# A change to a kernel

A Trainium2 kernel in Tile. Each change is traced through the code before it is run; then its result is given, and at the end why.

## The reference

~~~python
import numpy as np
def setup_inputs():
    n = 32
    c = 128
    h = 256
    w = 256
    return {'x': np.random.randn(n, c, h, w).astype(np.float32), 'kernel_size': 2, 'stride': 2}
def reference(x: np.ndarray, kernel_size: int, stride: int) -> np.ndarray:
    n, c, h, w = x.shape
    h_out = (h - kernel_size) // stride + 1
    w_out = (w - kernel_size) // stride + 1
    output = np.zeros((n, c, h_out, w_out), dtype=np.float32)
    for i in range(h_out):
        for j in range(w_out):
            h_start = i * stride
            w_start = j * stride
            window = x[:, :, h_start:h_start + kernel_size, w_start:w_start + kernel_size].copy()
            output[:, :, i, j] = np.mean(window, axis=(2, 3))
    return output
import numpy as _np_drawn
_drawn = setup_inputs
def setup_inputs():
    _np_drawn.random.seed(216353527)
    return _drawn()
~~~

## The kernel

This version passes the check below.

~~~python
from contextlib import ExitStack
import concourse.bass as bass
import concourse.tile as tile
from concourse import bass_utils, mybir
from concourse._compat import with_exitstack
@with_exitstack
def kernel_body(
    ctx: ExitStack,
    tc: tile.TileContext,
    x: bass.AP,
    kernel_size: bass.AP,
    stride: bass.AP,
    out: bass.AP,
):
    nc = tc.nc
    P = nc.NUM_PARTITIONS
    n, c, h, w = x.shape
    k = int(kernel_size)
    s = int(stride)
    h_out = (h - k) // s + 1
    w_out = (w - k) // s + 1
    R = n * c * h_out
    units = R // P if R % P == 0 else 0
    if k == 2 and s == 2 and h % 2 == 0 and w == 256 and units >= 1024:
        _pool_2x2(ctx, tc, x, out, units)
    else:
        _generic_pool(ctx, tc, x, out, k, s, n, c, h, w, h_out, w_out)
TILE = 32
def _pool_2x2(ctx, tc, x, out, units):
    nc = tc.nc
    P = nc.NUM_PARTITIONS
    f32 = mybir.dt.float32
    w = x.shape[3]
    w_out = w // 2
    sp, act, dve = nc.sync, nc.scalar, nc.vector
    xv = x.rearrange("n c (ho a) w -> (n c ho) (a w)", a=2)
    ov = out.rearrange("n c ho wo -> (n c ho) wo")
    in_pool = ctx.enter_context(tc.tile_pool(name="inp", bufs=2))
    out_pool = ctx.enter_context(tc.tile_pool(name="outp", bufs=3))
    ins = [in_pool.tile([P, TILE, 2 * w], f32, name="in_tile") for _ in range(2)]
    res = [out_pool.tile([P, TILE, w_out], f32, name="res") for _ in range(3)]
    def sem(name):
        return ctx.enter_context(nc.semaphore(name))
    loaded, free, stored = [[sem(f"{n}{b}") for b in range(2)] for n in ("loaded", "free", "stored")]
    halfway, summed, scaled, held, tail = [sem(n) for n in ("halfway", "summed", "scaled", "held", "tail")]
    def take(engine, sem, n=1):
        engine.wait_ge(sem, n)
        engine.sem_inc(sem, -n)
    def block(r0, g):
        rows = slice(r0, r0 + g * P)
        return xv[rows].rearrange("(p g) f -> p g f", p=P), ov[rows].rearrange("(p g) f -> p g f", p=P)
    whole, rest = divmod(units - 1, TILE)
    rest += 1
    xt = xv[0:whole * TILE * P].rearrange("(t p g) f -> t p g f", p=P, g=TILE)
    ot = ov[0:whole * TILE * P].rearrange("(t p g) f -> t p g f", p=P, g=TILE)
    parts, a = [], 0
    while a < rest:
        b = rest if rest - a <= 4 else a + (rest - a) // 2
        parts.append((a, b, sem(f"part{len(parts)}")))
        a = b
    def load(t, b):
        sp.dma_start(out=ins[b], in_=xt[t]).then_inc(loaded[b], 16)
    def sums(it, dst):
        dve.tensor_add(out=it[:, :, 0:w], in0=it[:, :, 0:w], in1=it[:, :, w:]).then_inc(halfway)
        take(dve, halfway)
        dve.tensor_add(out=dst, in0=it[:, :, 0:w:2], in1=it[:, :, 1:w:2]).then_inc(summed)
    def tile_sums(b):
        take(dve, stored[b], 16)
        take(dve, loaded[b], 16)
        sums(ins[b], res[b])
    def scale(dst, done=scaled):
        act.mul(out=dst, in_=dst, mul=0.25).then_inc(done)
    def scale_store(t, b, landed):
        take(act, summed)
        act.sem_inc(free[b])
        scale(res[b])
        take(act, scaled)
        act.dma_start(out=ot[t], in_=res[b]).then_inc(landed, 16)
    with tc.tile_critical():
        load(0, 0)
        load(1, 1)
        pairs = (whole - 2) // 2
        with sp.Fori(2, 2 + 2 * pairs, 2) as i:
            for b in range(2):
                take(sp, free[b])
                load(i + b, b)
        for t in range(2 + 2 * pairs, whole):
            take(sp, free[t % 2])
            load(t, t % 2)
        take(sp, free[whole % 2])
        it, dst = ins[whole % 2], res[2]
        for a, b, part in parts:
            sp.dma_start(out=it[:, a:b], in_=block((whole * TILE + a) * P, b - a)[0]).then_inc(part, 16)
        take(sp, held)
        sp.dma_start(out=ot[whole - 1], in_=res[(whole - 1) % 2]).then_inc(tail, 16)
        for b in range(2):
            dve.sem_inc(stored[b], 16)
        with dve.Fori(0, whole // 2):
            for b in range(2):
                tile_sums(b)
        if whole % 2:
            tile_sums(0)
        for a, b, part in parts:
            take(dve, part, 16)
            sums(it[:, a:b], dst[:, a:b])
        scale_store(0, 0, stored[0])
        pairs = (whole - 3) // 2
        with act.Fori(1, 1 + 2 * pairs, 2) as i:
            for b in (1, 0):
                scale_store(i + 1 - b, b, stored[b])
        for t in range(1 + 2 * pairs, whole - 1):
            scale_store(t, t % 2, stored[t % 2] if t < whole - 2 else tail)
        take(act, summed)
        scale(res[(whole - 1) % 2], held)
        for a, b, _ in parts:
            take(act, summed)
            scale(dst[:, a:b])
            take(act, scaled)
            act.dma_start(out=block((whole * TILE + a) * P, b - a)[1], in_=dst[:, a:b]).then_inc(tail, 16)
        take(sp, tail, 16 * (len(parts) + 2))
def _generic_pool(ctx, tc, x, out, k, s, n, c, h, w, h_out, w_out):
    nc = tc.nc
    P = nc.NUM_PARTITIONS
    planes = n * c
    xp = x.rearrange("n c h w -> (n c) h w")
    op = out.rearrange("n c ho wo -> (n c) ho wo")
    if h_out <= 0 or w_out <= 0 or planes == 0:
        return
    max_in_bytes_per_part = 48 * 1024
    def rows_for(bi):
        return (bi - 1) * s + k
    BI = 1
    while BI < h_out and rows_for(BI + 1) * w * 4 <= max_in_bytes_per_part:
        BI += 1
    inv = 1.0 / float(k * k)
    pool = ctx.enter_context(tc.tile_pool(name="gen", bufs=2))
    for p0 in range(0, planes, P):
        pn = min(P, planes - p0)
        for i0 in range(0, h_out, BI):
            bi = min(BI, h_out - i0)
            rows_needed = rows_for(bi)
            in_t = pool.tile([P, rows_for(BI), w], mybir.dt.float32, name="g_in")
            nc.sync.dma_start(
                out=in_t[:pn, :rows_needed, :],
                in_=xp[p0 : p0 + pn, i0 * s : i0 * s + rows_needed, :],
            )
            acc = pool.tile([P, BI, w_out], mybir.dt.float32, name="g_acc")
            first = True
            for di in range(k):
                for dj in range(k):
                    src = in_t[
                        :pn,
                        di : di + (bi - 1) * s + 1 : s,
                        dj : dj + (w_out - 1) * s + 1 : s,
                    ]
                    if first:
                        nc.vector.tensor_copy(out=acc[:pn, :bi, :], in_=src)
                        first = False
                    else:
                        nc.vector.tensor_add(
                            out=acc[:pn, :bi, :], in0=acc[:pn, :bi, :], in1=src
                        )
            nc.scalar.mul(out=acc[:pn, :bi, :], in_=acc[:pn, :bi, :], mul=inv)
            nc.scalar.dma_start(
                out=op[p0 : p0 + pn, i0 : i0 + bi, :], in_=acc[:pn, :bi, :]
            )
_INS = ['x', 'kernel_size', 'stride']
_OUTS = [((32, 128, 128, 128), 'float32')]
_NUMBERS = {'kernel_size': 2, 'stride': 2}
def kernel(**inputs):
    import numpy as _np
    import concourse.bacc as _bacc
    import concourse.tile as _tile
    from concourse import mybir as _mybir
    from concourse.bass_utils import run_bass_kernel_spmd as _run
    nc = _bacc.Bacc("TRN2", target_bir_lowering=False, num_devices=1)
    arrays, args = {}, []
    for name in _INS:
        if name in _NUMBERS:
            args.append(_NUMBERS[name])
            continue
        a = _np.ascontiguousarray(inputs[name])
        if a.dtype.kind in "iu":
            a = a.astype(_np.int64)
        arrays[f"in_{name}_dram"] = a
        args.append(nc.dram_tensor(f"in_{name}_dram", a.shape, _mybir.dt.from_np(a.dtype), kind="ExternalInput").ap())
    for i, (shape, dtype) in enumerate(_OUTS):
        dt = _mybir.dt.from_np(_np.dtype(dtype))
        args.append(nc.dram_tensor(f"out_{i}_dram", shape, dt, kind="ExternalOutput").ap())
    with _tile.TileContext(nc) as tc:
        kernel_body(tc, *args)
    r = _run(nc, [arrays], core_ids=[0])
    got = tuple(r.results[0][f"out_{i}_dram"] for i in range(len(_OUTS)))
    return got[0]
~~~

## The check

Each version is built for the chip and then run in the instruction-level simulator with its race detector on. The run must end, and the outputs must be finite and agree with the reference within bounds. A version can fail by a data race, a semaphore race, a deadlock, NaN or inf, wrong values, a read of memory that it has not written, or a refusal by the build. The simulator fills memory that was never written with NaN and refuses most reads of bytes that still belong to an earlier tile. Tile gives a tile its slot at its first write; tiles of one tag take their slots in the order in which the code first writes them, while other ready work may be reordered; a deadlock over slots is found when the kernel is built.

## Change 1, to the kernel above

~~~diff
--- before.py
+++ after.py
@@ -41,8 +41,11 @@
     res = [out_pool.tile([P, TILE, w_out], f32, name="res") for _ in range(3)]
     def sem(name):
         return ctx.enter_context(nc.semaphore(name))
+    first = sem("first")
     loaded, free, stored = [[sem(f"{n}{b}") for b in range(2)] for n in ("loaded", "free", "stored")]
-    halfway, summed, scaled, held, tail = [sem(n) for n in ("halfway", "summed", "scaled", "held", "tail")]
+    halfway, summed, scaled, held, ended, tail = [
+        sem(n) for n in ("halfway", "summed", "scaled", "held", "ended", "tail")
+    ]
     def take(engine, sem, n=1):
         engine.wait_ge(sem, n)
         engine.sem_inc(sem, -n)
@@ -77,7 +80,8 @@
         take(act, scaled)
         act.dma_start(out=ot[t], in_=res[b]).then_inc(landed, 16)
     with tc.tile_critical():
-        load(0, 0)
+        for p in (slice(0, P, 4), slice(1, P, 2), slice(2, P, 4)):
+            sp.dma_start(out=ins[0][p], in_=xt[0][p]).then_inc(first, 16)
         load(1, 1)
         pairs = (whole - 2) // 2
         with sp.Fori(2, 2 + 2 * pairs, 2) as i:
@@ -95,6 +99,8 @@
         sp.dma_start(out=ot[whole - 1], in_=res[(whole - 1) % 2]).then_inc(tail, 16)
         for b in range(2):
             dve.sem_inc(stored[b], 16)
+        take(dve, first, 48)
+        dve.sem_inc(loaded[0], 16)
         with dve.Fori(0, whole // 2):
             for b in range(2):
                 tile_sums(b)
@@ -114,10 +120,18 @@
         scale(res[(whole - 1) % 2], held)
         for a, b, _ in parts:
             take(act, summed)
-            scale(dst[:, a:b])
-            take(act, scaled)
-            act.dma_start(out=block((whole * TILE + a) * P, b - a)[1], in_=dst[:, a:b]).then_inc(tail, 16)
-        take(sp, tail, 16 * (len(parts) + 2))
+            to = block((whole * TILE + a) * P, b - a)[1]
+            if b < rest:
+                scale(dst[:, a:b])
+                take(act, scaled)
+                act.dma_start(out=to, in_=dst[:, a:b]).then_inc(tail, 16)
+            else:
+                scale(dst[:, a:b], ended)
+                for k, engine in enumerate((act, sp)):
+                    engine.wait_ge(ended, 1)
+                    engine.dma_start(out=to[k::2], in_=dst[k::2, a:b]).then_inc(tail, 16)
+        take(sp, tail, 16 * (len(parts) + 3))
+        sp.sem_inc(ended, -1)
 def _generic_pool(ctx, tc, x, out, k, s, n, c, h, w, h_out, w_out):
     nc = tc.nc
     P = nc.NUM_PARTITIONS
~~~

### Trace

1. The diff, hunk by hunk.
   - Semaphores: `first` and `ended` are new; no pool, tag or shape changes.
   - Head load: `load(0, 0)` becomes three `sp.dma_start` calls on partition-strided slices of `ins[0]` and `xt[0]`, each adding 16 to `first`.
   - DVE preamble: `take(dve, first, 48)`, then `dve.sem_inc(loaded[0], 16)`.
   - Tail: the last part is scaled onto `ended`, then stored as even partitions from `act` and odd partitions from `sp`, each adding 16 to `tail`.
   - Close: the `tail` wait uses `len(parts) + 3`, and `sp.sem_inc(ended, -1)` is added.

2. Sizes. R = 32·128·128 = 524288, so units = 4096. `divmod(4095, 32)` gives 127 and 31, so whole = 127 and rest = 32. The parts are (0,16), (16,24), (24,28) and (28,32), which is four. Only (28,32) has `b == rest`, so exactly one part takes the new branch. SBUF growth is nil. There are two new semaphores, 17 in all in this function, while the Trainium skill gives 256 per core in its overview.

3. Do the three slices cover tile 0? `slice(0, P, 4)` is 0, 4, ..., 124, 32 partitions. `slice(1, P, 2)` is every odd partition, 64 of them. `slice(2, P, 4)` is 2, 6, ..., 126, 32 of them. The sum is 128, with no partition named twice. Source and destination carry the same slice, so partition p receives `xt[0][p]`. No byte of `ins[0]` is left unwritten, and the three concurrent writes are disjoint.

4. Is a stepped partition slice an operand the DMA may have? The pattern for the first slice is dim 0 stepping four rows with count 32, followed by steps inside the row. The Trainium skill's DMA page says the generator takes the partition from dim 0 and warns about later dims that step whole partitions; here only dim 0 does. The exact-one-row rule on the SBUF page is for compute engines. No compute operand in the diff is stepped by partition: `scale(dst[:, a:b], ended)` covers all 128 rows. The warned form is absent. The skill does not say more on a dim 0 step above one for a DMA.

5. Can `take(dve, first, 48)` pass early? Three DMAs add 16 each and nothing else adds to `first`, so 48 is reachable only when all three have landed fully. Partial counts from different DMAs, against which the Trainium skill's DMA page warns, cannot make 48 without all of them. The take then subtracts 48 and leaves zero. Since the wait stands on DVE ahead of the loop, the first `tensor_add` over `ins[0]` is ordered after all three writes.

6. The credit `dve.sem_inc(loaded[0], 16)`: can it meet a real load's increment? In the first trip, `tile_sums(0)` takes `stored[0]` (seeded with 16), then `loaded[0]` at 16, leaving 0. The next increment of `loaded[0]` comes from `load(2, 0)`, which SP issues after `take(sp, free[0])`. `free[0]` is raised by ACT after `take(act, summed)`, and `summed` is raised by DVE's second add, which follows the `loaded[0]` take. So load 2 begins only after the credit was consumed, and its writes to `ins[0]` also follow the three first loads and the sums through the same chain.
   - Trip i = 2: load 2 adds 16 and DVE takes it in its second loop trip.
   - Middle trip: each load waits for its own `free[b]`, as with `loaded[1]`, which the diff does not touch.
   - Last: tile 126 uses buffer 0, handled by `if whole % 2: tile_sums(0)`.
   Takes of `loaded[0]` are 64 (tiles 0, 2, ..., 126); increments are 1 credit plus 63 loads. Balanced.

7. Does the tail order its data? For (28,32), ACT takes `summed`, runs the multiply raising `ended` on completion, then ACT waits `ended` ≥ 1 and issues even partitions. SP waits `ended` ≥ 1 and issues odd partitions. Both reads of `dst[:, 28:32]` follow the multiply's completion. `to[0::2]` and `to[1::2]` name alternate p in a (p g) block with g = 4, so the DRAM rows are disjoint and all 128 are written. `dst[k::2, a:b]` picks the same p, so values land in place.

8. Is `ended` read by a waiter after it is lowered? Only one increment exists and neither wait subtracts. SP lowers it after `take(sp, tail, 16 * (len(parts) + 3))`. That wait needs ACT's even-partition DMA, which ACT issues after its own `ended` wait. SP's own wait is earlier in its program. Both waits precede the lowering.

9. Does the `tail` total match? Adders: SP's store of tile 126, one; ACT's store of t = 125, as `range(125, 126)` passes `tail` because t equals whole − 2, one; parts 0 to 2, three; the split part, two. That is 7, times 16 = 112. The wait is 16·(4 + 3) = 112. Exact, and no smaller set reaches it.

10. Can SP and ACT wait on each other? SP's order at the end: the four part loads, `take(sp, held)`, the store of tile 126, wait `ended`, the odd store, wait `tail`. ACT raises `held` before the parts loop, and reaching `ended` needs only DVE sums over part loads that SP has already issued before `held`. ACT never waits for SP's later stores. No cycle.

11. `scaled` stays balanced: the last part neither raises nor takes it. `first` and `ended` return to zero. The loop variable `k` shadows nothing in `_pool_2x2`.

12. Weighing. No fault was found. The riskiest new access is the pair of interleaved, unordered DMA groups (head loads, split store); disjoint partitions close them, with `take(dve, first, 48)` and the two `ended` waits ordering them against compute. The residual doubt is how the tools treat stepped partition slices. The forecast is a pass.

Verdict before the run: it passes the check (chance of passing: 84 in 100).

### Result

The version passed the check. It also gave the right result on a Trainium2 chip.

## Why change 1 passed

A near version failed with a semaphore race:

~~~text
SemaphoreRace: DVE (I-100) waits for semaphore $100 loaded0 >= 32, which can be met by SP (I-68) (incremented it to 16), SP (I-69) (incremented it to 32) and also by SP (I-69) (incremented it to 32), SP (I-70) (incremented it to 48): on hardware the wait may pass after either.
~~~

From that version to this one:

~~~diff
--- before.py
+++ after.py
@@ -42,4 +42,5 @@
     def sem(name):
         return ctx.enter_context(nc.semaphore(name))
+    first = sem("first")
     loaded, free, stored = [[sem(f"{n}{b}") for b in range(2)] for n in ("loaded", "free", "stored")]
     halfway, summed, scaled, held, ended, tail = [
@@ -81,5 +82,5 @@
     with tc.tile_critical():
         for p in (slice(0, P, 4), slice(1, P, 2), slice(2, P, 4)):
-            sp.dma_start(out=ins[0][p], in_=xt[0][p]).then_inc(loaded[0], 16)
+            sp.dma_start(out=ins[0][p], in_=xt[0][p]).then_inc(first, 16)
         load(1, 1)
         pairs = (whole - 2) // 2
@@ -99,5 +100,6 @@
         for b in range(2):
             dve.sem_inc(stored[b], 16)
-        take(dve, loaded[0], 32)
+        take(dve, first, 48)
+        dve.sem_inc(loaded[0], 16)
         with dve.Fori(0, whole // 2):
             for b in range(2):
~~~

The change splits tile 0's load into three DMAs that run at once, and the easiest place to break it was the wait for them. Here each adds 16 to `first`, nothing else raises `first`, and DVE runs `take(dve, first, 48)`. 48 is the sum of all three, so no subset meets it. `dve.sem_inc(loaded[0], 16)` then gives the first `tile_sums(0)` its usual credit. The next raise of `loaded[0]`, by `load(i + b, b)`, sits behind `take(sp, free[b])`, which ACT raises only after DVE has used that credit.

In the near version the three DMAs raised `loaded[0]` and DVE ran `take(dve, loaded[0], 32)`, leaving 16 for the loop's own take. The message shows the wait for 32 being met by I-68 and I-69 or by I-69 and I-70: any two of three DMAs reach it, so passing does not say which slices have landed.

The rule comes from the message. The Trainium skill's DMA page supports it: DMAs in flight that share one semaphore can fill each other's count, and only the full count shows that all data landed.

The trace in hindsight. The forecast was right. Step 5 decided it: 48 needs all three DMAs, and nothing else raises `first`. Step 6 closes the credit to `loaded[0]`; recounted, 64 takes stand against 1 credit plus 63 loads. Step 9's total, 7 times 16 = 112, also holds.

Step 2's "17 in all in this function" holds too: the code makes 6 (`loaded`, `free`, `stored`), 6 (`halfway` to `tail`), 1 (`first`) and 4 parts, which is 17.

The result settles the doubt left in steps 4 and 12: DMA slices stepped by partition build, and ran right in the simulator and on the chip.

To carry over. When one load is split into several DMAs in flight on one semaphore, check that the wait asks for the sum of all their increments, and that every increment of that semaphore which the wait does not count is ordered after the wait or after the increments it counts.
